# A change to a kernel

A Trainium2 kernel in Tile for eight cores. Each change is traced through the code before it is run; then its result is given, and at the end why.

## The inputs

From the reference program:

~~~python
D_MODEL = 1024
BATCH = 1
SEQ = 512
DEPTH = 1
HEAD_DIM = 64
N_HEADS_NSA = 8
N_KV_NSA = 2
GROUP_NSA = N_HEADS_NSA // N_KV_NSA
N_HEADS_FOX = 8
MIX_WIDTH = (N_HEADS_NSA + N_HEADS_FOX) * HEAD_DIM
NSA_Q_W = N_HEADS_NSA * HEAD_DIM
NSA_KV_W = N_KV_NSA * HEAD_DIM
FOX_W = N_HEADS_FOX * HEAD_DIM
PROJ_SIZES = (NSA_Q_W, NSA_KV_W, NSA_KV_W, NSA_KV_W, NSA_KV_W, NSA_KV_W, NSA_KV_W,
              3 * N_HEADS_NSA, FOX_W, FOX_W, FOX_W, N_HEADS_FOX)
IN_WIDTH = sum(PROJ_SIZES)
D_FF = 2816
D_PLE = 256
ROPE_THETA = 500000.0
ROT_DIM = HEAD_DIM // 4
CMP_BLOCK = 32
CMP_STRIDE = 16
CMP_HIDDEN = 256
SEL_BLOCK = 64
SEL_TOPK = 16
WINDOW = 512
NSA_Q_BLOCK = 32
FOX_Q_BLOCK = 128
FORCED_SCORE = 1e6
EPS = 1e-6
NEG = -1e30
kernel_name = 'hybrid_nsa_fox_macaron_ple'
~~~

## The kernel

This version passes the check below. Parts that the changes do not touch are left out, as marked.

~~~python
import numpy as np
import ml_dtypes
import concourse.bass as bass
from concourse import mybir
BF = mybir.dt.bfloat16
F16 = mybir.dt.float16
F32 = mybir.dt.float32
I32 = mybir.dt.int32
AF = mybir.ActivationFunctionType
ALU = mybir.AluOpType
AX = mybir.AxisListType
GROUPS = [list(range(8))]
EPS = 1e-6
SCHEDULE = """
G2:PE:
G0:PE:
zs2:DVE:
t12:DVE:
sq2:ACT:
t22:POOL:
rc:PE:4
zs0:DVE:
# ... lines 23 to 38 left out
re2:ACT:
ss1:PE:0
G3:PE:
re0:ACT:
kku:DVE:
rl1:ACT:
qk2:DVE:
hk:PE:4
re1:ACT:
kvu:DVE:
vp1:PE:1
kvl:DVE:
hv:PE:
vv1:ACT:
# ... lines 53 to 203 left out
def input_shard_spec():
    c = ("core_a", "core_b", "hbm")
    return {
        "ffn1_wg": (None, None, c), "ffn1_wu": (None, None, c), "ffn1_wd": (None, c, None),
        "ffn2_wg": (None, None, c), "ffn2_wu": (None, None, c), "ffn2_wd": (None, c, None),
        "p": (None, None, c, None),
    }
# ... lines 211 to 236 left out
def kernel(tc, ins, outs):
    nc = tc.nc
    EN = mybir.EngineType
    V, A, P, T, S = nc.vector, nc.scalar, nc.gpsimd, nc.tensor, nc.sync
# ... lines 241 to 246 left out
    with tc.sbuf_pool(name="wp", bufs=1) as wp, tc.sbuf_pool(name="sp", bufs=1) as sp, \
# ... lines 248 to 250 left out
        def psum(shape, dt=F32, bank=None):
            if bank is None:
                bank = rot[0]
                rot[0] = (rot[0] + 1) % 8
            return pp.tile(shape, dt, name="ps", tag=f"ps{bank}")
        def mm(o, l, r, start, stop):
            return T.matmul(o, l, r, start=start, stop=stop)
        x_sb = sp.tile([128, 4, 1024], BF, name="x_sb", tag="xsb")
        xv = ins["x"][0].rearrange("(t p) c -> p t c", p=128)
        def load_x(ts):
            for t in ts:
                S.dma_start(out=x_sb[:, t, :], in_=xv[:, t, :])
        ident = wp.tile([128, 128], BF, name="idbs")
        gf1 = wp.tile([128, 8], BF, name="gc_f1")
        load_x((0,))
        S.dma_start(out=ident[:], in_=idb_d[:, :])
        S.dma_start(out=gf1[:], in_=ins["ffn1_norm"][0, :].rearrange("(t p) -> p t", p=128))
        load_x((1,))
        ident = ident[:]
        cb = wp.tile([128, cb_np.shape[1]], BF, name="cb")
        negid, ones, cmask, triu, blk, qident = [cb[:, i * 128:(i + 1) * 128] for i in range(6)]
        mcq = cb[:, 768:892]
        def load_ffn(nm, chunks, dma, between=None):
            wg = wp.tile([128, 8, 352], BF, name=nm + "g")
            wu = wp.tile([128, 8, 352], BF, name=nm + "u", tag="fu")
            wd = wp.tile([128, 3, 1024], BF, name=nm + "d", tag="fd")
# ... lines 277 to 288 left out
        f1 = load_ffn("ffn1", 4, S.dma_start, between=lambda: load_x((2, 3)))
        S.dma_start(out=cb[:], in_=cb_d[:, :])
        x64 = wp.tile([64, 1024], BF, name="x64")
        S.dma_start(out=x64[:], in_=ins["x"][0][bass.ds(pid * 64, 64), :])
        def gain_cols(nm, dma=S.dma_start):
            g = wp.tile([128, 8], BF, name="gc_" + nm)
            dma(out=g[:], in_=ins[nm][0, :].rearrange("(t p) -> p t", p=128))
            return g
        gmix = gain_cols("mix_norm")
        w = ins["w_in"][0]
        win = wp.tile([128, 8, 708], BF, name="win")
        def wpiece(col, src, n):
            S.dma_start(out=win[:, :, col:col + n], in_=src.rearrange("(t p) c -> p t c", p=128))
        def kvsrc(i):
            return w[:, 512 + i * 128:512 + (i + 1) * 128][:, bass.ds((pid // 4) * 64, 64)]
# ... lines 304 to 316 left out
        c16 = wp.tile([128, c16_np.shape[1]], F16, name="c16")
        S.dma_start(out=c16[:], in_=c16_d[:, :])
        id16, perm, shift, shiftp = c16[:, 0:128], c16[:, 128:256], c16[:, 256:320], c16[:, 320:384]
        cos2, sin2 = c16[:, 384:896], c16[:, 896:1408]
        w1t = wp.tile([128, 2, 16, 256], BF, name="w1t", tag="w1")
        w1 = {"k": w1t[:, 0], "v": w1t[:, 1]}
        w1v_ = {s: ins[f"cmp_{s}_w1"][0].rearrange("(j p) c -> p j c", p=128) for s in "kv"}
        S.dma_start(out=w1["k"][:, 0:8], in_=w1v_["k"][:, 0:8])
        posn = wp.tile([16, 2, 128], BF, name="posn")
        for si, s in enumerate("kv"):
            S.dma_start(out=posn[:, si, :], in_=ins[f"cmp_pos_{s}"][0].rearrange("(j a) d -> j (a d)", a=2))
        gh = wp.tile([128, 3], BF, name="gh")
# ... lines 329 to 332 left out
        gkc = wp.tile([32, 64], BF, name="gkc")
        S.dma_start(out=gkc[0:31, :], in_=ins["k_norm_cmp"][0, :].partition_broadcast(31))
        bfg = wp.tile([128, 1], BF, name="bfg")
        S.dma_start(out=bfg[:], in_=ins["b_forget"][0, bass.ds(pid, 1)].partition_broadcast(128))
        NOSYNC = mybir.DependencyInfo(mybir.DependencyClass.NoSync, mybir.DependencyReason.DATA)
        tables = {"cur": None, "users": []}
        def preload(name):
            i = A.preload_act_table_set(name)
            for u in tables["users"]:
                tc.add_manual_dep(i.ins, u.ins.name, NOSYNC, reason="act table order")
            tables["cur"], tables["users"] = i, []
        def act(o, i_, func, **kw):
            i = A.activation(o, i_, func, **kw)
            if tables["cur"] is not None:
                tc.add_manual_dep(i.ins, tables["cur"].ins.name, NOSYNC, reason="act table order")
            tables["users"].append(i)
            return i
        def bc(ap, axis, shape):
            return ap.unsqueeze(axis).broadcast_to(shape)
        one32 = wp.tile([1, 1], F32, name="one32")
        P.memset(one32[:], 1.0)
        eps_t = wp.tile([128, 1], F32, name="eps_t")
        P.memset(eps_t[:], EPS)
        xfl = wp.tile([128, 1], F32, name="xfl")
        P.memset(xfl[:], 1e-4)
        def rsqrt(v, scale, shape):
            tg = f"rq{shape[0]}_{shape[1]}"
            y = tp.tile(shape, F32, name="rqy", tag=tg)
            act(y[:], v, AF.Ln, bias=eps_t[0:shape[0], :], scale=scale)
            act(y[:], y[:], AF.Exp, scale=-0.5)
            return y
        def scaled_and_ss(hps, gain, mat, odt=F32, between=None):
            ss = psum([128, 64])
            hg = tp.tile([128, 8, 64], odt, name="hg", tag="hg" if odt == F32 else "hgb")
            sq = tp.tile([128, 512], BF, name="sq")
            for c, (h, d0, n) in enumerate(hps):
                A.activation(sq[:, d0 * 64:(d0 + n) * 64], h, AF.Square)
                V.tensor_tensor(hg[:, d0:d0 + n, :], h.rearrange("p (d t) -> p d t", d=n), bc(gain[:, d0:d0 + n], 2, [128, n, 64]), op=ALU.mult)
                for d in range(d0, d0 + n):
                    mm(ss[:], mat, sq[:, d * 64:(d + 1) * 64], d == 0, d == 7)
                if between:
                    between(c, hg)
            return hg, ss
        def normed(hps, gain, odt, nm, mat=None, scale=1.0 / 1024, parts=(8,)):
            hg, ss = scaled_and_ss(hps, gain, ones if mat is None else mat)
            R = rsqrt(ss[:], scale, [128, 64])
            res = []
            d = 0
            for i, n in enumerate(parts):
                a = sp.tile([128, n, 64], odt, name=f"{nm}_{i}")
                V.tensor_tensor(a[:], hg[:, d:d + n, :], bc(R[:], 1, [128, n, 64]), op=ALU.mult)
                res.append(a)
                d += n
            return res
        AGP = (2, 2, 4)
        def gather(a, nm, row=None):
            nch = len(a)
            recv = [sp.tile([128, 8, a[c].shape[1] * 64], a[0].dtype, name=f"{nm}r{c}", tag=f"ag{c}") for c in range(nch)]
            rr = [] if row is None else [sp.tile([128, 8, 64], F32, name="row" + nm, tag="R1")]
            al = recv + rr
            with tc.collective(replica_groups=GROUPS, shared_outs=[r[:] for r in al], sems=len(al)) as cc:
                incs = [cc.remote_dma_broadcast_einops(al[c][:], a[c][:].rearrange("p d t -> p (d t)") if c < nch else row,
                                                       remote_sem=cc.sems[c], repeat="R p f -> S p R f") for c in range(len(al))]
                for c in range(len(al)):
                    cc.wait_inc(cc.sems[c], incs[c], acquire=[al[c][:]])
            aT = [recv[c][:, :, i * 64:(i + 1) * 64] for c in range(nch) for i in range(a[c].shape[1])]
            return (aT, rr[0][:].rearrange("p r t -> p (r t)")) if rr else aT
        def gather_row(row):
            r = sp.tile([128, 8, 64], F32, name="row", tag="R1")
            with tc.collective(replica_groups=GROUPS, shared_outs=[r[:]], sems=1) as cc:
                inc = cc.remote_dma_broadcast_einops(r[:], row, remote_sem=cc.sems[0], repeat="R p f -> S p R f")
                cc.wait_inc(cc.sems[0], inc, acquire=[r[:]])
            return r[:].rearrange("p r t -> p (r t)")
        FT = [128, 128, 96]
        def ffn(rhs, wts, resid, nm, colR, hooks, banks, then=None):
            wg, wu, wd = wts
            hid = sp.tile([128, 3, 512], BF, name=nm + "hid", tag="hid")
# ... lines 410 to 423 left out
            def glu(*halves):
                st = []
                for ft, h in halves:
# ... lines 427 to 429 left out
                    gr, th, ur, sl = [tp.tile([128, 256], F32, name=n)[0:m, :] for n in ("gr", "thh", "ur", "slh")]
# ... lines 431 to 437 left out
                    R = R[0:m, cs]
                    def one(gr=gr, g=g, R=R, th=th):
                        V.tensor_tensor(gr, g, R, op=ALU.mult)
                        act(th, gr, AF.Tanh, scale=0.5)
# ... lines 442 to 501 left out
            sr3 = sp.tile([128, 4, 8, 64], BF, name=nm + "sr3", tag="wo")
            send = [sp.tile([128, 8, 2, 64], BF, name=f"{nm}s{c}", tag=f"snd{c}")[:] for c in range(3)]
            send += [sr3[:, k].unsqueeze(2) for k in range(2)]
            recv = [sp.tile([128, 8, 128], BF, name=f"{nm}v{c}", tag=f"rcv{c}")[:] for c in range(3)] + [sr3[:, 2], sr3[:, 3]]
            RC = [(0, 2), (2, 2), (4, 2), (6, 1), (7, 1)]
            def down(o, d, ft, cs=slice(0, 512)):
                m = FT[ft]
                mm(o, wd[0:m, ft, d * 128:(d + 1) * 128], hid[0:m, ft, cs], ft == 0, ft == 2)
            def evac(d, o, r0=0, n=8):
                eng = A.copy if d % 2 == 0 or (n < 8 and r0 == 0) else V.tensor_copy
                c, j = (d // 2, d % 2) if d < 6 else (d - 3, 0)
                eng(send[c][:, r0:r0 + n, j, :], o.rearrange("p (r t) -> p r t", r=n))
# ... lines 514 to 540 left out
            def reduce(c):
                d0, n = RC[c]
                o = d0 % 2 * 64
                for r in range(8):
                    mm(hs[d0 // 2][:, o:o + n * 64], qident, recv[c][:, r, :], False, r == 7 and o + n * 64 == 128)
            more = then[0] if then else []
            with tc.collective(replica_groups=GROUPS, shared_outs=recv + more, sems=5 + len(more)) as cc:
                incs = [cc.remote_dma_broadcast_einops(recv[c], send[c].rearrange("p r n t -> p r (n t)"),
                                                       remote_sem=cc.sems[c], rearrange="R p S f -> S p R f") for c in range(5)]
                for c in range(5):
                    cc.wait_inc(cc.sems[c], incs[c], acquire=[recv[c]])
                    if then:
                        reduce(c)
# ... lines 554 to 562 left out
        def hilo(hs, nm):
            hi = sp.tile([128, 512], BF, name=nm + "hi")
            lo = sp.tile([128, 512], BF, name=nm + "lo")
            for h, d0, n in hs:
                sl = slice(d0 * 64, (d0 + n) * 64)
                A.copy(hi[:, sl], h)
                V.tensor_tensor(lo[:, sl], h, hi[:, sl], op=ALU.subtract)
            return [hi, lo]
        preload("natural_log_exp_and_others")
        warm = wp.tile([128, 640], BF, name="warm")
        P.memset(warm[:, 0:512], 0.0)
        P.memset(warm[:, 512:640], 1.0)
        def heat(n, w=512, bank=None):
            o = psum([128, 512], bank=bank)
            for _ in range(n):
                mm(o[:, 0:w], warm[:, 0:128], warm[:, 0:w], True, True)
        gf1f = wp.tile([128, 8], F32, name="gf1f")
        P.tensor_copy(gf1f[:], gf1[:])
        heat(3)
        xT = sp.tile([128, 8, 512], BF, name="xT", tag="xT")
        ssx = sp.tile([128, 2], F32, name="ssx")
        ssx2 = sp.tile([128, 2], F32, name="ssx2")
        fbanks = {(0, 0): 5, (1, 0): 6, (2, 0): 7, (0, 1): 0, (1, 1): 3, (2, 1): 4,
                  "down": (1, 2, 5, 6, 7, 0, 3, 1, 2), "h": (5, 6, 7, 0)}
        def trans(ts=(0, 1), banks=((1, 2), (3, 4))):
# ... lines 588 to 600 left out
        def sumsq(t):
            junk = tp.tile([128, 1024], BF, name="junk", tag="sl")
            A.activation(junk[:], x_sb[:, t, :], AF.Square, accum_out=ssx[:, t:t + 1] if t < 2 else ssx2[:, t - 2:t - 1])
        def row01():
            sumsq(1)
            junk = tp.tile([128, 1024], BF, name="junkv", tag="hg")
# ... lines 607 to 611 left out
            rh = tp.tile([128, 2], BF, name="rh")
            rl = tp.tile([128, 2], F32, name="rl")
# ... lines 614 to 617 left out
        def trans23():
            rx = rsqrt(ssx2[:], 1.0 / 1024, [128, 2])
            preload("exp_and_others")
            for t in (2, 3):
                V.tensor_scalar(x_sb[:, t, :], x_sb[:, t, :], rx[:, t - 2:t - 1], None, op0=ALU.mult)
            trans((2, 3), ((1, 2), (3, 4)))
        drx = tp.tile([128, 2, 2, 128], BF, name="drx", tag="th")
        R1 = sp.tile([128, 256], F32, name="R1", tag="R1")
        def rowR():
            rp = psum([128, 256], bank=0)
            for k in range(2):
                mm(rp[:], warm[:, 512:640], drx[:, k].rearrange("p a b -> p (a b)"), k == 0, k == 1)
            A.copy(R1[:], rp[:])
        xs = {n: sp.tile([64, 1], F32, name="xs" + n) for n in ("s", "r")}
        gm = sp.tile([128, 8, 64], F32, name="gm")
        xinv = sp.tile([128, 64], F32, name="xinv")
        xd = sp.tile([64, 64], BF, name="xd")
        xps = []
        def xscale(step):
            if step == 0:
                junk = tp.tile([128, 1024], BF, name="junk", tag="sl")
# ... lines 639 to 645 left out
            else:
                xp = psum([128, 64], bank=4)
                mm(xp[:], ones[0:64, :], xd[:], True, True)
                xps.append(xp)
                V.tensor_tensor(gm[:], bc(xp[:], 1, [128, 8, 64]), bc(gmix[:], 2, [128, 8, 64]), op=ALU.mult)
        xo = sp.tile([128, 512], BF, name="xo")
        kcp = {k: sp.tile([128, 16, 32], BF, name="kcp" + k) for k in ("k", "v")}
        def own_x():
            pt = psum([128, 8, 64], BF, bank=4)
            for d in range(8):
                T.transpose(pt[:, d, :], x64[:, d * 128:(d + 1) * 128], ident[0:64, 0:64])
            A.copy(xo[:], pt[:].rearrange("p d t -> p (d t)"))
        def pos_cols():
            pp_ = psum([128, 2, 16], BF, bank=3)
            for si, s in enumerate("kv"):
                T.transpose(pp_[:, si, :], posn[:, si, :], ident[0:16, 0:16])
            for si, s in enumerate("kv"):
                V.tensor_copy(kcp[s][:, :, 31], pp_[:, si, :])
        sq1 = tp.tile([128, 512], BF, name="sq1", tag="sq")
        a1, incs1, ss1 = [], [], []
        aG = [sp.tile([128, 8, 128], F16, name=f"a1r{c}", tag=f"ag{c}") for c in range(4)]
        rowG = sp.tile([128, 8, 64], F32, name="rowa1", tag="R1")
        al1 = [r[:] for r in aG] + [rowG[:]]
        def send1(c, src, cc):
            incs1.append(cc.remote_dma_broadcast_einops(al1[c], src, remote_sem=cc.sems[5 + c], repeat="R p f -> S p R f"))
        def a1_piece(c, hc, cc):
            h, d0, n = hc
            if not c:
                ss1.append(psum([128, 64], bank=2))
            a = sp.tile([128, n, 64], F16, name=f"a1_{c}")
            V.tensor_tensor(a[:], h.rearrange("p (d t) -> p d t", d=n), gm[:, d0:d0 + n, :], op=ALU.mult)
            A.activation(sq1[:, d0 * 64:(d0 + n) * 64], h, AF.Square)
            a1.append(a)
            send1(c, a[:].rearrange("p d t -> p (d t)"), cc)
            if c:
                ss_part(c - 1)
        def ss_part(c):
            for d in (2 * c, 2 * c + 1):
                mm(ss1[0][:], ones, sq1[:, d * 64:(d + 1) * 64], d == 0, d == 7)
        def a1_row(cc):
            ss_part(3)
            Rh = rsqrt(ss1[0][:], 1.0 / 1024, [128, 64])
            V.tensor_tensor(Rh[:], Rh[:], xinv[:], op=ALU.mult)
            send1(4, Rh[:], cc)
            for c in range(5):
                cc.wait_inc(cc.sems[5 + c], incs1[c], acquire=[al1[c]])
        h1 = ffn([xT[:, d, :] for d in range(8)], f1, [xo], "f1", lambda h: None if h else R1, (trans, row01, trans23, rowR, own_x, xscale), fbanks,
                 (al1, a1_piece, a1_row))
        aT = [aG[d // 2][:, :, d % 2 * 64:(d % 2 + 1) * 64] for d in range(8)]
        Rrow = rowG[:].rearrange("p r t -> p (r t)")
        rot[0] = 4
        h1hl = [sp.tile([128, 512], BF, name="h1" + x) for x in ("hi", "lo")]
        for h, d0, n in h1:
            sl = slice(d0 * 64, (d0 + n) * 64)
            A.copy(h1hl[0][:, sl], h)
            V.tensor_tensor(h1hl[1][:, sl], h, h1hl[0][:, sl], op=ALU.subtract)
        cosA = wp.tile([128, 512], F16, name="cosA")
        sinA = wp.tile([128, 512], F16, name="sinA")
        P.tensor_copy(cosA[0:64, :], cos2[0:64, :])
        P.memset(cosA[64:128, :], 1.0)
        P.tensor_copy(sinA[0:64, :], sin2[0:64, :])
        P.memset(sinA[64:128, :], 0.0)
        ghf = sp.tile([128, 3], F32, name="ghf")
        P.tensor_scalar(ghf[:, 0:1], gh[:, 0:1], 0.125, None, op0=ALU.mult)
        P.tensor_copy(ghf[:, 1:2], gh[:, 1:2])
        P.memset(ghf[64:128, 2:3], 1.0)
        P.tensor_copy(ghf[0:64, 2:3], gh[0:64, 2:3])
        ctab = wp.tile([128, 3, 512], F16, name="ctab")
        stab = wp.tile([128, 3, 512], F16, name="stab")
        for g in range(3):
            V.tensor_scalar(ctab[:, g, :], (cosA[:] if g < 2 else cos2), ghf[:, g:g + 1], None, op0=ALU.mult)
            V.tensor_scalar(stab[:, g, :], (sinA[:] if g < 2 else sin2), ghf[:, g:g + 1], None, op0=ALU.mult)
        bfc = sp.tile([128, 1], F32, name="bfc")
        P.tensor_copy(bfc[:], bfg[:])
        vv = sp.tile([128, 4, 3, 65], BF, name="vv")
        P.memset(vv[:, :, :, 64:65], 1.0)
        vcm = sp.tile([128, 65], BF, name="vcm")
        P.memset(vcm[:], 1.0)
        pcz = sp.tile([128, 512], BF, name="pcz")
        qf = sp.tile([128, 512], F16, name="qf")
        kcmT = sp.tile([128, 31], F16, name="kcmT")
        qkT = [sp.tile([128, 512], F16, name=f"qkT{g}") for g in range(3)]
        kz = sp.tile([128, 512], F16, name="kz")
        for z in (pcz[:], qf[:], kcmT[:], qkT[2][64:128, :], kz[64:128, :]):
            P.memset(z, 0.0)
        P.memset(qf[0:3, :], 16.0)
        RB = (1, 2, 3, 5, 4, 6, 7, 0)
        G = [psum([128, 512], bank=RB[g]) for g in range(4)]
        def proj(g, d):
            return mm(G[g][:].rearrange("p (a b) -> p a b", a=8), win[:, d, g * 128:(g + 1) * 128], aT[d], d == 0, d == 7)
        for gs in ((0, 1, 2), (3,)):
            for d in range(4):
                for g in gs:
                    proj(g, d)
        aF = sp.tile([128, 8, 512], F16, name="aF", tag="xT")
        for d in range(8):
            P.tensor_copy(aF[:, d, :].rearrange("p (r t) -> p r t", r=8), aT[d])
        behind = V.tensor_copy(sp.tile([128, 8], BF, name="behind")[:], aT[7][:, :, 0])
        SYNC = mybir.DependencyInfo(mybir.DependencyClass.Sync, mybir.DependencyReason.DATA)
        def gated(**kw):
            i = S.dma_start(**kw)
            tc.add_manual_dep(i.ins, behind.ins.name, SYNC, reason="load behind the exchange")
            return i
        w2 = {}
        gated(out=w1["k"][:, 8:16], in_=w1v_["k"][:, 8:16])
        gated(out=w1["v"], in_=w1v_["v"])
        for s in ("k", "v"):
            w2[s] = wp.tile([128, 2, 64], BF, name="w2" + s)
            gated(out=w2[s][:], in_=ins[f"cmp_{s}_w2"][0].rearrange("(j p) c -> p j c", p=128))
        gout = wp.tile([128, 8], BF, name="gout")
        gated(out=gout[0:64, :], in_=ins["out_norm_nsa"][0, :].rearrange("(r p) -> p r", p=64))
        gated(out=gout[64:128, :], in_=ins["out_norm_fox"][0, :].rearrange("(r p) -> p r", p=64))
        wo = sp.tile([128, 8, 1024], BF, name="wo", tag="wo")
        gated(out=wo[0:64], in_=ins["w_out"][0][0:512, :].rearrange("(r p) c -> p r c", p=64))
        gated(out=wo[64:128], in_=ins["w_out"][0][512:1024, :].rearrange("(r p) c -> p r c", p=64))
        gf2 = gain_cols("ffn2_norm", gated)
        f2 = load_ffn("ffn2", 1, gated)
        gpl = gain_cols("ple_gate_norm", gated)
        gpn = gain_cols("ple_norm", gated)
        wpp = wp.tile([128, 2, 1024], BF, name="wpp")
        gated(out=wpp[:], in_=ins["ple_w_proj"][0].rearrange("(t p) c -> p t c", p=128))
        p64 = wp.tile([64, 256], BF, name="p64")
        gated(out=p64[:], in_=ins["p"][0, 0])
        def gatherb(eng, s, lo, hi, src, first):
            for half in range(2):
                v = src[lo:hi, :].rearrange("p (n j two) -> p j n two", two=2, j=8)
                dst = kcp[s][lo:hi, 8 * half:8 * half + 8, 0:31]
                if eng is None:
                    R = Rrow[lo:hi, :].rearrange("p (n j two) -> p j n two", two=2, j=8)
                    V.tensor_tensor(dst, v[:, :, half:half + 31, first], R[:, :, half:half + 31, first], op=ALU.mult)
                else:
                    eng(dst, v[:, :, half:half + 31, first])
        tasks = {}
        def task(name, eng, us, deps, fn, alloc=None, frees=(), ready=0.0, alt=None):
            tasks[name] = dict(name=name, eng=eng, us=us, deps=list(deps), fn=fn, alloc=alloc, frees=list(frees), seq=len(tasks), ready=ready, alt=alt)
        ps_ = {}
        sb_ = {}
        def pst(name, shape, dt=F32):
            ps_[name] = psum(shape, dt, bank=tasks[name]["bank"])
            return ps_[name]
        shared = {"R0": "snd1", "R1": "snd2", "R2": "rcv1", "zs0": "rcv2"}
        def sbt(name, shape, dt=F32):
            sb_[name] = sp.tile(shape, dt, name=name, **({"tag": shared[name]} if name in shared else {}))
            return sb_[name]
        MMC = 0.000513
        def cp(name):
            return A.copy if tasks[name]["eng"] == "ACT" else V.tensor_copy
        for g in range(4):
            def f_g(g=g):
                for d in range(4, 8):
                    proj(g, d)
            task(f"G{g}", "PE", 1.05, [], f_g)
            if g == 3:
                break
            def f_zs(g=g):
                V.tensor_tensor(sbt(f"zs{g}", [128, 512], F16)[:], G[g][:], Rrow, op=ALU.mult)
            task(f"zs{g}", "DVE", 0.6, [f"G{g}"], f_zs, frees=[f"G{g}"])
            for nm, dt, tab in (("sq", BF, None), ("t1", F16, ctab), ("t2", F16, stab)):
                def f_m(g=g, nm=nm, dt=dt, tab=tab):
                    z = sb_[f"zs{g}"]
                    o = sbt(f"{nm}{g}", [128, 512], dt)
                    if tasks[f"{nm}{g}"]["eng"] == "ACT":
                        A.activation(o[:], z[:], AF.Square)
                    else:
                        (P if tasks[f"{nm}{g}"]["eng"] == "POOL" else V).tensor_tensor(o[:], z[:], z[:] if tab is None else tab[:, g, :], op=ALU.mult)
                task(f"{nm}{g}", "DVE", 0.335, [f"zs{g}"], f_m, alt=("ACT", 0.52) if tab is None else ("POOL", 1.4))
            def f_ss(g=g):
                mm(pst(f"ss{g}", [128, 512])[:], blk, sb_[f"sq{g}"][:], True, True)
            task(f"ss{g}", "PE", 0.27, [f"sq{g}"], f_ss, alloc="M")
            def f_ro(g=g):
                o = pst(f"ro{g}", [128, 512])
                mm(o[:], id16, sb_[f"t1{g}"][:], True, False)
                mm(o[:], perm, sb_[f"t2{g}"][:], False, True)
            task(f"ro{g}", "PE", 0.53, [f"t1{g}", f"t2{g}"], f_ro, alloc="M")
            def f_rl(g=g):
                act(sbt(f"R{g}", [128, 512])[:], ps_[f"ss{g}"][:], AF.Ln, bias=eps_t[:], scale=1.0 / 64)
            task(f"rl{g}", "ACT", 0.57, [f"ss{g}"], f_rl, frees=[f"ss{g}"])
            def f_re(g=g):
                act(sb_[f"R{g}"][:], sb_[f"R{g}"][:], AF.Exp, scale=-0.5)
            task(f"re{g}", "ACT", 0.52, [f"rl{g}"], f_re)
            def f_qk(g=g):
                m = 128 if g < 2 else 64
                V.tensor_tensor(qkT[g][0:m, :], ps_[f"ro{g}"][0:m, :], sb_[f"R{g}"][0:m, :], op=ALU.mult)
            task(f"qk{g}", "DVE", 0.6, [f"re{g}", f"ro{g}"], f_qk, frees=[f"ro{g}"])
        task("kzs", "DVE", 0.26, ["qk1"], lambda: (P if tasks["kzs"]["eng"] == "POOL" else V).tensor_copy(kz[0:64, :], qkT[1][0:64, :]), alt=("POOL", 0.55))
        task("qfz", "POOL", 0.55, ["qk0"], lambda: (P if tasks["qfz"]["eng"] == "POOL" else V).tensor_copy(qf[64:128, :], qkT[0][64:128, :]), alt=("DVE", 0.26))
        task("kfz", "POOL", 0.35, ["kzs"], lambda: P.memset(qkT[1][0:64, :], 0.0))
        def f_lo():
            o = pst("lo", [64, 512])
            mm(o[:], shift, sb_["t12"][:], True, False)
            mm(o[:], shiftp, sb_["t22"][:], False, True)
        task("lo", "PE", 0.72, ["t12", "t22"], f_lo, alloc="M")
        task("kku", "ACT", 0.52, ["ro2"], lambda: gatherb(cp("kku"), "k", 64, 128, ps_["ro2"], 1), frees=["ro2"], alt=("DVE", 0.65))
        task("kkl", "DVE", 0.65, ["lo"], lambda: gatherb(cp("kkl"), "k", 0, 64, ps_["lo"], 0), frees=["lo"], alt=("ACT", 0.52))
        task("kvu", "DVE", 0.65, ["G3"], lambda: gatherb(None, "v", 64, 128, G[3], 1), frees=["G3"])
        task("kvl", "DVE", 0.65, ["G3"], lambda: gatherb(None, "v", 0, 64, G[3], 0), frees=["G3"])
        def f_rc():
            o = pst("rc", [128, 4])
            for t in range(4):
                mm(o[:, t:t + 1], Rrow[0:1, t * 128:(t + 1) * 128], one32[0:1, :], True, True)
        task("rc", "PE", 0.4, [], f_rc, alloc="M")
        task("rcol", "DVE", 0.07, ["rc"], lambda: V.tensor_copy(sbt("rcol", [128, 4])[:], ps_["rc"][:]), frees=["rc"])
        gafl = sp.tile([128, 4, 4], F32, name="gafl")
        for c in range(2):
            def f_vp(c=c):
                z = pst(f"vp{c}", [128, 2, 196])
                for i in range(2):
                    t = 2 * c + i
                    for d in range(8):
                        mm(z[:, i, :], aF[:, d, t * 128:(t + 1) * 128], win[:, d, 512:708], d == 0, d == 7)
            task(f"vp{c}", "PE", 1.68, [], f_vp, alloc="M", ready=5.0)
            def f_gf(c=c):
                V.tensor_tensor(gafl[:, 2 * c:2 * c + 2, :], ps_[f"vp{c}"][:, :, 192:196], bc(sb_["rcol"][:, 2 * c:2 * c + 2], 2, [128, 2, 4]), op=ALU.mult)
            task(f"gf{c}", "DVE", 0.08, [f"vp{c}", "rcol"], f_gf, frees=[f"vp{c}"])
            def f_vv(c=c):
                for i in range(2):
                    t = 2 * c + i
                    A.activation(vv[:, t, :, 0:64], ps_[f"vp{c}"][:, i, 0:192].rearrange("p (a b) -> p a b", a=3), AF.Copy, scale=sb_["rcol"][:, t:t + 1])
            task(f"vv{c}", "ACT", 0.6, [f"vp{c}", "rcol"], f_vv, frees=[f"vp{c}"])
        def split3(x, nm, dt=BF):
            c3 = sbt(nm, [128, 4, 3], dt)
            res = sp.tile([128, 4], F32, name=nm + "r")
            P.tensor_copy(c3[:, :, 0], x)
            P.tensor_tensor(res[:], x, c3[:, :, 0], op=ALU.subtract)
            P.tensor_copy(c3[:, :, 1], res[:])
            P.tensor_tensor(c3[:, :, 2], res[:], c3[:, :, 1], op=ALU.subtract)
# ... lines 872 to 878 left out
        def f_cps():
            cps = pst("cps", [128, 4, 3])
            nl3 = sb_["nl3"]
            mm(cps[:], triu, nl3[:], True, False)
            for t in range(3):
                mm(cps[:, t + 1:4, :], ones, bc(nl3[:, t, :], 1, [128, 3 - t, 3]), False, t == 2)
        task("cps", "PE", 0.1, ["nl3"], f_cps, alloc="M")
        task("ncol", "DVE", 0.08, ["cps"], lambda: V.tensor_reduce(sbt("ncol", [128, 4])[:], ps_["cps"][:], axis=AX.X, op=ALU.add), frees=["cps"])
        task("c3", "POOL", 1.1, ["ncol"], lambda: (P.tensor_scalar(sb_["ncol"][:], sb_["ncol"][:], 1.0 / 16, None, op0=ALU.mult), split3(sb_["ncol"][:], "c3", F16)))
        def f_crp():
            o = pst("crp", [128, 4, 128], F16)
            for t in range(4):
                T.transpose(o[0:3, t, :], sb_["c3"][:, t, :], id16)
        task("crp", "PE", 0.46, ["c3"], f_crp, alloc="M")
        task("crow", "DVE", 0.33, ["crp", "kfz"], lambda: cp("crow")(qkT[1][0:3, :], ps_["crp"][0:3].rearrange("p a b -> p (a b)")), frees=["crp"], alt=("ACT", 0.48))
        def sigm(nm, src, shape, us, deps, frees=()):
            task(nm + "0", "DVE", us, deps, lambda: V.tensor_scalar(sbt(nm, shape)[:], src(), -40.0, None, op0=ALU.max), frees=frees)
            task(nm + "1", "ACT", us, [nm + "0"], lambda: act(sb_[nm][:], sb_[nm][:], AF.Exp, scale=-1.0))
            task(nm + "2", "ACT", us, [nm + "1"], lambda: act(sb_[nm][:], sb_[nm][:], AF.Ln, bias=1.0))
            task(nm + "3", "ACT", us, [nm + "2"], lambda: act(sb_[nm][:], sb_[nm][:], AF.Exp, scale=-1.0))
        sigm("sg", lambda: gafl[:, :, 0:3], [128, 4, 3], 0.1, ["gf0", "gf1"])
        nmx = sp.tile([128, 3, 4], F32, name="nmx")
        prs = sp.tile([128, 3, 1280], BF, name="prs", tag="xsb")
        pqs = [sp.tile([128, 1280], BF, name=f"pqs{k}", tag=tg) for k, tg in enumerate(("snd0", "rcv0", "hid"))]
        oab = sp.tile([128, 4, 2, 64], BF, name="oab")
        acc = sp.tile([128, 4, 64], F32, name="oacc")
# ... lines 905 to 909 left out
        OFF = [0, 128, 384, 768]
        merged = []
        def merge_tasks(u, dep):
            O = lambda: ps_["O" + u]
# ... lines 914 to 918 left out
            task("m1" + u, "DVE", 0.07, [dep], lambda: V.tensor_scalar(sbt("rc" + u, [128, 4])[:], O()[:, :, 64], 1e-30, None, op0=ALU.max))
            task("m2" + u, "DVE", 0.09, ["m1" + u], lambda: V.reciprocal(sb_["rc" + u][:], sb_["rc" + u][:]))
            task("m3" + u, "DVE", 0.07, ["m2" + u, "sg3"], lambda: V.tensor_tensor(sb_["rc" + u][:], sb_["sg"][:, :, k], sb_["rc" + u][:], op=ALU.mult))
            def f4():
                merged.append(u)
                r = bc(sb_["rc" + u][:], 2, [128, 4, 64])
                if len(merged) == 1:
                    V.tensor_tensor(acc[:], O()[:, :, 0:64], r, op=ALU.mult)
                else:
                    t2 = tp.tile([128, 4, 64], F32, name="t2m")
                    V.tensor_tensor(t2[:], O()[:, :, 0:64], r, op=ALU.mult)
                    if len(merged) == 2:
                        P.tensor_tensor(acc[:], acc[:], t2[:], op=ALU.add)
                    else:
                        V.tensor_tensor(oab[:, :, 0, :], acc[:], t2[:], op=ALU.add)
            task("m4" + u, "DVE", 0.5, ["m3" + u], f4, frees=["O" + u])
        for u in "swf":
            ui = units[u][2]
            for i in range(4):
# ... lines 938 to 941 left out
                def fA(u=u, i=i, n=n, key=key):
                    qT, kT, ui = units[u]
                    z = pst("A" + key, [128, 512])
                    mm(z[:, 0:n], qT[:, i * 128:(i + 1) * 128], kT[:, 0:n], True, False)
                    mm(z[:, n - 128:n], ident, cmask, False, True)
                task("A" + key, "PE", (n + 128) * MMC, ["qfz" if u == "f" else "qk0", {"s": "kzs", "w": "qk2", "f": "kfz"}[u]] + (["crow"] if u == "f" else []), fA, alloc="S")
                def fr(i=i, n=n, key=key, ui=ui):
                    V.tensor_reduce(nmx[:, ui, i:i + 1], ps_["A" + key][:, 0:n], axis=AX.X, op=ALU.max, negate=True)
                task("r" + key, "DVE", 0.067 + n * 0.00104, ["A" + key], fr)
                def fB(i=i, n=n, key=key, ui=ui, pr=pr):
                    act(pr, ps_["A" + key][:, 0:n], AF.Exp, bias=nmx[:, ui, i:i + 1])
                task("B" + key, "ACT", 0.145 + n * 0.000826, ["r" + key], fB, frees=["A" + key])
                def fC(i=i, key=key, pr=pr):
                    o = pst("C" + key, [128, 512], BF)
                    for j in range(i + 1):
                        T.transpose(o[:, j * 128:(j + 1) * 128], pr[:, j * 128:(j + 1) * 128], ident)
                task("C" + key, "PE", 0.067 * (i + 1), ["B" + key], fC, alloc="T")
                def fc(n=n, key=key, pq=pq):
                    cp("c" + key)(pq, ps_["C" + key][:, 0:n])
                task("c" + key, "DVE", 0.067 + n * 0.00052, ["C" + key], fc, frees=["C" + key], alt=("ACT", 0.05 + n * 0.00085))
                def fD(u=u, i=i, ui=ui, pq=pq):
                    if i == 0:
                        pst("O" + u, [128, 4, 65])
                    for j in range(i + 1):
                        mm(ps_["O" + u][:, i, :], pq[:, j * 128:(j + 1) * 128], vv[:, j, ui, :], j == 0, j == i)
                dn = "O" + u if i == 0 else "D" + key
                task(dn, "PE", 0.035 * (i + 1), ["c" + key, "vv0"] + (["vv1"] if i > 1 else []) + ([] if i == 0 else ["O" + u if i == 1 else f"D{u}{i - 1}"]), fD, alloc="O" if i == 0 else None)
            merge_tasks(u, f"D{u}3")
        for si, s in enumerate("kv"):
            def f_h(si=si, s=s):
                if si == 0:
                    pst("hk", [128, 4, 32])
                for m in range(2):
                    for j in range(16):
                        mm(ps_["hk"][:, si * 2 + m, :], w1[s][:, j, m * 128:(m + 1) * 128], kcp[s][:, j, :], j == 0, j == 15)
            task("h" + s, "PE", 0.8, [f"k{s}u", f"k{s}l"] + (["hk"] if si else []), f_h, alloc=None if si else "M", ready=(3.0, 6.3)[si])
        def f_hb():
            posb = sp.tile([128, 4, 1], F32, name="posb")
            V.tensor_copy(posb[:], ps_["hk"][:, :, 31:32])
            V.tensor_tensor(sbt("hb", [128, 4, 31])[:], ps_["hk"][:, :, 0:31], posb[:].broadcast_to([128, 4, 31]), op=ALU.add)
            gated(out=wp_late(), in_=ins["ple_w_gate"][0].rearrange("(t p) c -> p t c", p=128))
        wpg = []
        def wp_late():
            wpg.append(wp.tile([128, 8, 1024], BF, name="wpg", tag="w1"))
            return wpg[0][:]
        task("hb", "DVE", 0.4, ["hk", "hv"], f_hb, frees=["hk"])
        sigm("ht", lambda: sb_["hb"][:], [128, 4, 31], 0.2, ["hb"])
        task("hs", "POOL", 0.4, ["ht3"], lambda: P.tensor_tensor(sbt("hs", [128, 4, 31], BF)[:], sb_["ht"][:], sb_["hb"][:], op=ALU.mult))
        def f_cv():
            o = pst("cv", [32, 2, 64])
            for si, s in enumerate("kv"):
                for m in range(2):
                    mm(o[0:31, si, :], sb_["hs"][:, si * 2 + m, :], w2[s][:, m, :], m == 0, m == 1)
        task("cv", "PE", 0.35, ["hs"], f_cv, alloc="M")
        task("vcm", "ACT", 0.1, ["cv"], lambda: A.copy(vcm[0:31, 0:64], ps_["cv"][0:31, 1, :]), frees=["cv"])
        def f_kj():
            A.activation(sbt("kj", [32, 64])[0:31, :], ps_["cv"][0:31, 0, :], AF.Square, accum_out=sbt("ks", [32, 1])[0:31, :])
        task("kj", "ACT", 0.2, ["cv"], f_kj)
        task("kr1", "ACT", 0.19, ["kj"], lambda: act(sbt("kr", [32, 1])[0:31, :], sb_["ks"][0:31, :], AF.Ln, bias=eps_t[0:31, :], scale=1.0 / 64))
        task("kr2", "ACT", 0.1, ["kr1"], lambda: act(sb_["kr"][0:31, :], sb_["kr"][0:31, :], AF.Exp, scale=-0.5))
        task("kcn", "DVE", 0.2, ["kr2"], lambda: V.scalar_tensor_tensor(sbt("kcn", [32, 64], F16)[0:31, :], ps_["cv"][0:31, 0, :], sb_["kr"][0:31, :], gkc[0:31, :], op0=ALU.mult, op1=ALU.mult), frees=["cv"])
        task("kt", "PE", 0.25, ["kcn"], lambda: T.transpose(pst("kt", [64, 32], F16)[:, 0:31], sb_["kcn"][0:31, :], id16[0:31, 0:31]), alloc="M")
        task("ktc", "DVE", 0.08, ["kt"], lambda: V.tensor_copy(kcmT[0:64, :], ps_["kt"][:, 0:31]), frees=["kt"])
        def f_sc():
            sc = pst("sc", [128, 4, 31])
            mm(sc[:].rearrange("p a b -> p (a b)"), ident, mcq, True, False)
            for i in range(4):
                mm(sc[:, i, :], qkT[0][:, i * 128:(i + 1) * 128], kcmT[:], False, i == 3)
        task("sc", "PE", 0.2, ["ktc", "qk0"], f_sc, alloc="M")
        task("mx1", "DVE", 0.19, ["sc"], lambda: V.tensor_reduce(sbt("mxc", [128, 4, 1])[:].rearrange("p a b -> p (a b)"), ps_["sc"][:], axis=AX.X, op=ALU.max))
        task("mx2", "DVE", 0.07, ["mx1"], lambda: V.tensor_scalar(sb_["mxc"][:], sb_["mxc"][:], -1e29, None, op0=ALU.max))
        task("xc", "DVE", 0.2, ["mx2"], lambda: V.tensor_tensor(sbt("xc", [128, 4, 31])[:], ps_["sc"][:], sb_["mxc"][:].broadcast_to([128, 4, 31]), op=ALU.subtract), frees=["sc"])
        task("pcn", "ACT", 0.2, ["xc"], lambda: act(sbt("pcn", [128, 4, 31], BF)[:], sb_["xc"][:], AF.Exp))
        def f_ptc():
            o = pst("ptc", [32, 512], BF)
            for i in range(4):
                T.transpose(o[0:31, i * 128:(i + 1) * 128], sb_["pcn"][:, i, :], ident)
        task("ptc", "PE", 0.46, ["pcn"], f_ptc, alloc="M")
        task("pcc", "DVE", 0.33, ["ptc"], lambda: cp("pcc")(pcz[0:31, :], ps_["ptc"][0:31, :]), frees=["ptc"], alt=("ACT", 0.48))
        def f_oc():
            o = pst("Oc", [128, 4, 65])
            for i in range(4):
                mm(o[:, i, :], pcz[:, i * 128:(i + 1) * 128], vcm[:], True, True)
        task("Oc", "PE", 0.22, ["pcc", "vcm"], f_oc, alloc="O")
        merge_tasks("c", "Oc")
        for item in SCHEDULE.split():
            n, eng, bank = item.split(":")
            if n in tasks:
                assert eng == tasks[n]["eng"] or eng == tasks[n]["alt"][0]
                tasks[n]["eng"] = eng
                tasks[n]["bank"] = RB[int(bank)] if bank else None
        pTt = sp.tile([128, 2, 64], BF, name="pTt")
        last = max(k for k, x in enumerate(SCHEDULE.split()) if x[0] == "H")
# ... lines 1035 to 1049 left out
        oT = sp.tile([128, 8, 64], BF, name="oT")
# ... lines 1051 to 1056 left out
        gpnh = sp.tile([128, 8], F32, name="gpnh")
# ... lines 1058 to 1060 left out
        om = sp.tile([128, 8, 64], BF, name="om")
        with tc.collective(replica_groups=GROUPS, shared_outs=[om[:]], sems=1) as cc:
            inc = cc.remote_dma_broadcast_einops(om[:], oT[:], remote_sem=cc.sems[0], rearrange="R p S f -> S p R f")
            cc.wait_inc(cc.sems[0], inc, acquire=[om[:]])
        mhg, mss = scaled_and_ss([(om[:].rearrange("p a b -> p (a b)"), 0, 8)], gout, blk)
        Rm = rsqrt(mss[:], 1.0 / 512, [128, 64])
        Re = rsqrt(ess[:], 1.0 / 1024, [128, 64])
        mx = []
        for k in range(2):
            mx.append(sp.tile([128, 4, 64], F16, name=f"mx{k}"))
            V.tensor_tensor(mx[k][:], mhg[:, 4 * k:4 * k + 4, :], bc(Rm[:], 1, [128, 4, 64]), op=ALU.mult)
        e = sp.tile([128, 8, 64], F32, name="e_0")
        heat(5, bank=3)
        h2, a2 = [], []
        ss2 = psum([128, 64], bank=7)
        sq2 = tp.tile([128, 512], BF, name="sq")
        def ss_add(c):
            h, d0, n = h2[c]
            for d in range(d0, d0 + n):
                mm(ss2[:], ones, sq2[:, d * 64:(d + 1) * 64], d == 0, d == 7)
        d0 = 0
        for c, n in enumerate(AGP):
# ... lines 1083 to 1090 left out
            a = sp.tile([128, n, 64], BF, name=f"a2_{c}")
# ... lines 1092 to 1099 left out
        def send_row():
            ss_add(2)
            R2 = rsqrt(ss2[:], 1.0 / 1024, [128, 64])
            R2row.append(gather_row(R2[:]))
            h2hl.extend(hilo(h2, "h2"))
            V.tensor_tensor(e[:], ehg[:], bc(Re[:], 1, [128, 8, 64]), op=ALU.mult)
# ... lines 1106 to 1109 left out
        CH = [(0, 1), (1, 1), (2, 2), (4, 2), (6, 2)]
# ... lines 1111 to 1121 left out
        def zr(c):
            n = CH[c][1]
            z = sp.tile([128, n, 64], F32, name=f"zr{c}")
            V.tensor_tensor(z[:], zgs[c][:], bc(R3[:], 1, [128, n, 64]), op=ALU.mult)
            act(z[:], z[:], AF.Tanh, scale=0.5)
            E1.append(z)
        oss = [sp.tile([64, n * 128], BF, name=f"os{c}") for c, (d0, n) in enumerate(CH)]
        ges = {}
        def ge(c):
            d0, n = CH[c]
            ges[c] = tp.tile([128, n, 64], F32, name=f"ge{n}")
            V.scalar_tensor_tensor(ges[c][:], E1[c][:], 1.0, e[:, d0:d0 + n, :], op0=ALU.add, op1=ALU.mult)
        def fin(c):
            d0, n = CH[c]
            of = tp.tile([128, n * 64], BF, name=f"of{n}")
            o = d0 % 2 * 64
            V.tensor_tensor(of[:], ges[c][:].rearrange("p a b -> p (a b)"), h3[d0 // 2][0][:, o:o + n * 64], op=ALU.add)
            pt = psum([64, n, 128], BF, bank=(6, 7, 5, 6, 7)[c])
            for d in range(n):
                T.transpose(pt[:, d, :], of[:, d * 64:(d + 1) * 64], ident)
            A.copy(oss[c][:], pt[:].rearrange("p a b -> p (a b)"))
        for f, c in ((zr, 0), (zr, 1), (zr, 2), (zr, 3), (ge, 0), (ge, 1), (fin, 0), (fin, 1), (zr, 4), (ge, 2), (fin, 2), (ge, 3), (fin, 3), (ge, 4), (fin, 4)):
            f(c)
        ogt = [sp.tile([64, 8, 256], BF, name=f"og{k}", tag=("snd0", "rcv0", "xsb", "ag2")[k]) for k in range(4)]
        ogs = [ogt[d0 // 2][:, :, d0 % 2 * 128:(d0 % 2 + n) * 128] for d0, n in CH]
        nc_ = len(CH)
        with tc.collective(replica_groups=GROUPS, shared_outs=ogs, sems=nc_) as cc:
            incs = [cc.remote_dma_broadcast_einops(ogs[c], oss[c][:], remote_sem=cc.sems[c], repeat="R p f -> S p R f") for c in range(nc_)]
            for c in range(nc_):
                cc.wait_inc(cc.sems[c], incs[c], acquire=[ogs[c]])
        for k in range(4):
            S.dma_start(out=outr[:, :, k * 256:(k + 1) * 256], in_=ogt[k][:])
~~~

## The check

Each version is built for the chip and then run in the instruction-level simulator with its race detector on. The run must end, and the outputs must be finite and agree with the reference within bounds. A version can fail by a data race, a semaphore race, a deadlock, NaN or inf, wrong values, a read of memory that it has not written, or a refusal by the build. The simulator fills memory that was never written with NaN and refuses most reads of bytes that still belong to an earlier tile. Tile gives a tile its slot at its first write; tiles of one tag take their slots in the order in which the code first writes them, while other ready work may be reordered; a deadlock over slots is found when the kernel is built.

## Change 1, to the kernel above

~~~diff
--- before.py
+++ after.py
@@ -12,6 +12,10 @@
 GROUPS = [list(range(8))]
 EPS = 1e-6
 SCHEDULE = """
+Ga2:PE:
+Ga0:PE:
+Ga1:PE:
+Ga3:PE:
 G2:PE:
 G0:PE:
 zs2:DVE:
@@ -656,18 +660,37 @@
                 T.transpose(pt[:, d, :], x64[:, d * 128:(d + 1) * 128], ident[0:64, 0:64])
             A.copy(xo[:], pt[:].rearrange("p d t -> p (d t)"))
         def pos_cols():
-            pp_ = psum([128, 2, 16], BF, bank=3)
+            pp_ = psum([128, 2, 16], BF, bank=4)
             for si, s in enumerate("kv"):
                 T.transpose(pp_[:, si, :], posn[:, si, :], ident[0:16, 0:16])
             for si, s in enumerate("kv"):
                 V.tensor_copy(kcp[s][:, :, 31], pp_[:, si, :])
+        cosA = wp.tile([128, 512], F16, name="cosA")
+        sinA = wp.tile([128, 512], F16, name="sinA")
+        P.tensor_copy(cosA[0:64, :], cos2[0:64, :])
+        P.memset(cosA[64:128, :], 1.0)
+        P.tensor_copy(sinA[0:64, :], sin2[0:64, :])
+        P.memset(sinA[64:128, :], 0.0)
+        ghf = sp.tile([128, 3], F32, name="ghf")
+        P.memset(ghf[64:128, 2:3], 1.0)
+        ctab = wp.tile([128, 3, 512], F16, name="ctab")
+        stab = wp.tile([128, 3, 512], F16, name="stab")
+        def table(n):
+            if n == 0:
+                V.tensor_scalar(ghf[:, 0:1], gh[:, 0:1], 0.125, None, op0=ALU.mult)
+                V.tensor_copy(ghf[:, 1:2], gh[:, 1:2])
+                V.tensor_copy(ghf[0:64, 2:3], gh[0:64, 2:3])
+            g = (2, 0, 1)[n // 2]
+            dst, src = ((ctab, cosA[:] if g < 2 else cos2), (stab, sinA[:] if g < 2 else sin2))[n % 2]
+            V.tensor_scalar(dst[:, g, :], src, ghf[:, g:g + 1], None, op0=ALU.mult)
         sq1 = tp.tile([128, 512], BF, name="sq1", tag="sq")
-        a1, incs1, ss1 = [], [], []
-        aG = [sp.tile([128, 8, 128], F16, name=f"a1r{c}", tag=f"ag{c}") for c in range(4)]
+        a1, incs1, ss1, behind = [], [], [], []
+        aG = [sp.tile([128, 2, 8, 64], F16, name=f"a1r{c}", tag=f"ag{c}") for c in range(4)]
         rowG = sp.tile([128, 8, 64], F32, name="rowa1", tag="R1")
         al1 = [r[:] for r in aG] + [rowG[:]]
         def send1(c, src, cc):
-            incs1.append(cc.remote_dma_broadcast_einops(al1[c], src, remote_sem=cc.sems[5 + c], repeat="R p f -> S p R f"))
+            pat = "R p d t -> S p d R t" if c < 4 else "R p f -> S p R f"
+            incs1.append(cc.remote_dma_broadcast_einops(al1[c], src, remote_sem=cc.sems[5 + c], repeat=pat))
         def a1_piece(c, hc, cc):
             h, d0, n = hc
             if not c:
@@ -675,8 +698,10 @@
             a = sp.tile([128, n, 64], F16, name=f"a1_{c}")
             V.tensor_tensor(a[:], h.rearrange("p (d t) -> p d t", d=n), gm[:, d0:d0 + n, :], op=ALU.mult)
             A.activation(sq1[:, d0 * 64:(d0 + n) * 64], h, AF.Square)
+            for n in ((), (0, 1), (2,), (3, 4))[c]:
+                table(n)
             a1.append(a)
-            send1(c, a[:].rearrange("p d t -> p (d t)"), cc)
+            send1(c, a[:], cc)
             if c:
                 ss_part(c - 1)
         def ss_part(c):
@@ -687,11 +712,13 @@
             Rh = rsqrt(ss1[0][:], 1.0 / 1024, [128, 64])
             V.tensor_tensor(Rh[:], Rh[:], xinv[:], op=ALU.mult)
             send1(4, Rh[:], cc)
+            behind.append(V.tensor_copy(sp.tile([128, 8], BF, name="behind")[:], aG[2][:, 0, :, 0]))
+            table(5)
             for c in range(5):
                 cc.wait_inc(cc.sems[5 + c], incs1[c], acquire=[al1[c]])
         h1 = ffn([xT[:, d, :] for d in range(8)], f1, [xo], "f1", lambda h: None if h else R1, (trans, row01, trans23, rowR, own_x, xscale), fbanks,
                  (al1, a1_piece, a1_row))
-        aT = [aG[d // 2][:, :, d % 2 * 64:(d % 2 + 1) * 64] for d in range(8)]
+        aT = [aG[d // 2][:, d % 2].rearrange("p r t -> p (r t)") for d in range(8)]
         Rrow = rowG[:].rearrange("p r t -> p (r t)")
         rot[0] = 4
         h1hl = [sp.tile([128, 512], BF, name="h1" + x) for x in ("hi", "lo")]
@@ -699,22 +726,6 @@
             sl = slice(d0 * 64, (d0 + n) * 64)
             A.copy(h1hl[0][:, sl], h)
             V.tensor_tensor(h1hl[1][:, sl], h, h1hl[0][:, sl], op=ALU.subtract)
-        cosA = wp.tile([128, 512], F16, name="cosA")
-        sinA = wp.tile([128, 512], F16, name="sinA")
-        P.tensor_copy(cosA[0:64, :], cos2[0:64, :])
-        P.memset(cosA[64:128, :], 1.0)
-        P.tensor_copy(sinA[0:64, :], sin2[0:64, :])
-        P.memset(sinA[64:128, :], 0.0)
-        ghf = sp.tile([128, 3], F32, name="ghf")
-        P.tensor_scalar(ghf[:, 0:1], gh[:, 0:1], 0.125, None, op0=ALU.mult)
-        P.tensor_copy(ghf[:, 1:2], gh[:, 1:2])
-        P.memset(ghf[64:128, 2:3], 1.0)
-        P.tensor_copy(ghf[0:64, 2:3], gh[0:64, 2:3])
-        ctab = wp.tile([128, 3, 512], F16, name="ctab")
-        stab = wp.tile([128, 3, 512], F16, name="stab")
-        for g in range(3):
-            V.tensor_scalar(ctab[:, g, :], (cosA[:] if g < 2 else cos2), ghf[:, g:g + 1], None, op0=ALU.mult)
-            V.tensor_scalar(stab[:, g, :], (sinA[:] if g < 2 else sin2), ghf[:, g:g + 1], None, op0=ALU.mult)
         bfc = sp.tile([128, 1], F32, name="bfc")
         P.tensor_copy(bfc[:], bfg[:])
         vv = sp.tile([128, 4, 3, 65], BF, name="vv")
@@ -732,19 +743,11 @@
         RB = (1, 2, 3, 5, 4, 6, 7, 0)
         G = [psum([128, 512], bank=RB[g]) for g in range(4)]
         def proj(g, d):
-            return mm(G[g][:].rearrange("p (a b) -> p a b", a=8), win[:, d, g * 128:(g + 1) * 128], aT[d], d == 0, d == 7)
-        for gs in ((0, 1, 2), (3,)):
-            for d in range(4):
-                for g in gs:
-                    proj(g, d)
-        aF = sp.tile([128, 8, 512], F16, name="aF", tag="xT")
-        for d in range(8):
-            P.tensor_copy(aF[:, d, :].rearrange("p (r t) -> p r t", r=8), aT[d])
-        behind = V.tensor_copy(sp.tile([128, 8], BF, name="behind")[:], aT[7][:, :, 0])
+            return mm(G[g][:], win[:, d, g * 128:(g + 1) * 128], aT[d], d == 0, d == 7)
         SYNC = mybir.DependencyInfo(mybir.DependencyClass.Sync, mybir.DependencyReason.DATA)
         def gated(**kw):
             i = S.dma_start(**kw)
-            tc.add_manual_dep(i.ins, behind.ins.name, SYNC, reason="load behind the exchange")
+            tc.add_manual_dep(i.ins, behind[0].ins.name, SYNC, reason="load behind the exchange")
             return i
         w2 = {}
         gated(out=w1["k"][:, 8:16], in_=w1v_["k"][:, 8:16])
@@ -794,12 +797,16 @@
             def f_g(g=g):
                 for d in range(4, 8):
                     proj(g, d)
-            task(f"G{g}", "PE", 1.05, [], f_g)
+            def f_ga(g=g):
+                for d in range(4):
+                    proj(g, d)
+            task(f"Ga{g}", "PE", 1.05, [], f_ga, ready=1.5 if g == 3 else 0.0)
+            task(f"G{g}", "PE", 1.05, [f"Ga{g}"], f_g, ready=1.3)
             if g == 3:
                 break
             def f_zs(g=g):
                 V.tensor_tensor(sbt(f"zs{g}", [128, 512], F16)[:], G[g][:], Rrow, op=ALU.mult)
-            task(f"zs{g}", "DVE", 0.6, [f"G{g}"], f_zs, frees=[f"G{g}"])
+            task(f"zs{g}", "DVE", 0.6, [f"G{g}"], f_zs, frees=[f"G{g}"], ready=2.6)
             for nm, dt, tab in (("sq", BF, None), ("t1", F16, ctab), ("t2", F16, stab)):
                 def f_m(g=g, nm=nm, dt=dt, tab=tab):
                     z = sb_[f"zs{g}"]
@@ -837,13 +844,13 @@
         task("lo", "PE", 0.72, ["t12", "t22"], f_lo, alloc="M")
         task("kku", "ACT", 0.52, ["ro2"], lambda: gatherb(cp("kku"), "k", 64, 128, ps_["ro2"], 1), frees=["ro2"], alt=("DVE", 0.65))
         task("kkl", "DVE", 0.65, ["lo"], lambda: gatherb(cp("kkl"), "k", 0, 64, ps_["lo"], 0), frees=["lo"], alt=("ACT", 0.52))
-        task("kvu", "DVE", 0.65, ["G3"], lambda: gatherb(None, "v", 64, 128, G[3], 1), frees=["G3"])
-        task("kvl", "DVE", 0.65, ["G3"], lambda: gatherb(None, "v", 0, 64, G[3], 0), frees=["G3"])
+        task("kvu", "DVE", 0.65, ["G3"], lambda: gatherb(None, "v", 64, 128, G[3], 1), frees=["G3"], ready=2.6)
+        task("kvl", "DVE", 0.65, ["G3"], lambda: gatherb(None, "v", 0, 64, G[3], 0), frees=["G3"], ready=2.6)
         def f_rc():
             o = pst("rc", [128, 4])
             for t in range(4):
                 mm(o[:, t:t + 1], Rrow[0:1, t * 128:(t + 1) * 128], one32[0:1, :], True, True)
-        task("rc", "PE", 0.4, [], f_rc, alloc="M")
+        task("rc", "PE", 0.4, [], f_rc, alloc="M", ready=2.6)
         task("rcol", "DVE", 0.07, ["rc"], lambda: V.tensor_copy(sbt("rcol", [128, 4])[:], ps_["rc"][:]), frees=["rc"])
         gafl = sp.tile([128, 4, 4], F32, name="gafl")
         for c in range(2):
@@ -852,8 +859,8 @@
                 for i in range(2):
                     t = 2 * c + i
                     for d in range(8):
-                        mm(z[:, i, :], aF[:, d, t * 128:(t + 1) * 128], win[:, d, 512:708], d == 0, d == 7)
-            task(f"vp{c}", "PE", 1.68, [], f_vp, alloc="M", ready=5.0)
+                        mm(z[:, i, :], aT[d][:, t * 128:(t + 1) * 128], win[:, d, 512:708], d == 0, d == 7)
+            task(f"vp{c}", "PE", 1.68, [], f_vp, alloc="M", ready=1.3)
             def f_gf(c=c):
                 V.tensor_tensor(gafl[:, 2 * c:2 * c + 2, :], ps_[f"vp{c}"][:, :, 192:196], bc(sb_["rcol"][:, 2 * c:2 * c + 2], 2, [128, 2, 4]), op=ALU.mult)
             task(f"gf{c}", "DVE", 0.08, [f"vp{c}", "rcol"], f_gf, frees=[f"vp{c}"])
@@ -974,7 +981,7 @@
                 for m in range(2):
                     for j in range(16):
                         mm(ps_["hk"][:, si * 2 + m, :], w1[s][:, j, m * 128:(m + 1) * 128], kcp[s][:, j, :], j == 0, j == 15)
-            task("h" + s, "PE", 0.8, [f"k{s}u", f"k{s}l"] + (["hk"] if si else []), f_h, alloc=None if si else "M", ready=(3.0, 6.3)[si])
+            task("h" + s, "PE", 0.8, [f"k{s}u", f"k{s}l"] + (["hk"] if si else []), f_h, alloc=None if si else "M", ready=(6.0, 9.2)[si])
         def f_hb():
             posb = sp.tile([128, 4, 1], F32, name="posb")
             V.tensor_copy(posb[:], ps_["hk"][:, :, 31:32])
~~~

### Trace

1. Hunks in order.
 - SCHEDULE: four new PE items, Ga2, Ga0, Ga1, Ga3, placed at the head.
 - `pos_cols`: PSUM bank 3 becomes 4.
 - Table block: cosA, sinA, ghf, ctab and stab move above the first ffn. The ghf arithmetic goes from Pool to DVE, inside `table(n)`.
 - aG: [128, 8, 128] becomes [128, 2, 8, 64], tags ag0 to ag3. `send1` gets a new pattern for c < 4.
 - `a1_piece`: calls `table` and sends `a[:]` in 3-D.
 - `a1_row`: adds the `behind` copy of aG[2] and `table(5)` before the wait loop.
 - aT: contiguous 512-column views. The old table block is removed.
 - `proj` loses its split view. The inline first-half matmuls, aF (tag xT) and the old `behind` are removed. `gated` uses `behind[0]`.
 - Tasks Ga/G, new `ready` values, and vp reading aT in place of aF.

2. Schedule items. Is every new name a task with a legal engine? `task(f"Ga{g}", "PE", ...)` runs for g = 0..3, before `if g == 3: break`. `item.split(":")` on "Ga2:PE:" gives an empty bank, so None, and `f_ga` never calls `pst`. The assertion holds because eng is PE. All four Ga items precede G2 and G0, so d = 0..3 is issued before d = 4..7 for each G. The group opens at d == 0 and ends at d == 7, as before. The G tiles sit in banks 1, 2, 3 and 5, one group per bank, so no `first_mm` crosses groups. Closed.

3. `pos_cols` in bank 4. Its output is [128, 2, 16] bf16, 64 bytes in one bank. `own_x` and `xp` use ps4 too, and `xps.append(xp)` keeps `xp` for some reader. The call of `pos_cols` is not printed, nor are lines 639 to 645. The three are tiles of one tag, taken in written order, and the printed `V.tensor_copy(kcp[s][:, :, 31], pp_[:, si, :])` ends this one's use. Nothing printed gives a fault.

4. Tables: are all the bytes written before `table` reads them? Trips: c=0 gives none, c=1 gives n=0,1, c=2 gives 2, c=3 gives 3,4, and `a1_row` gives 5. With `(2, 0, 1)[n // 2]`, n=0,1 fill ctab and stab for g=2, n=2,3 for g=0, n=4,5 for g=1: all six. At n == 0 columns 0 and 1 of ghf are written for 128 rows, column 2 for rows 0:64. Rows 64:128 of column 2 come from `P.memset(ghf[64:128, 2:3], 1.0)`. cosA and sinA each get both halves from Pool, out of c16, whose load stands earlier. The operands are SBUF tensors and a [128, 1] fp32 scalar, legal for VectorE. Closed.

5. The loop variable: `for n in (...)[c]` rebinds n in `a1_piece`. Does a later line use the old n? `a`, the gm slice and the sq1 slice all stand above the loop. Below it are only `a1.append(a)`, `send1(c, a[:], cc)` and `ss_part(c - 1)`. Harmless.

6. New exchange layout. The source is [128, 2, 64] (p d t), and the destination [128, 2, 8, 64] reads as p, d, R, t, which is "S p d R t". Four chunks of two d each cover d = 0..7. Elements: 2·64·8 = 1024 per partition, as before. The row, c = 4, keeps its old pattern against [128, 8, 64]. Then `aG[d // 2][:, d % 2].rearrange("p r t -> p (r t)")` is 512 contiguous columns with rank r at r*64. For d=0 this is aG[0][:, 0], for d=3 aG[1][:, 1], for d=7 aG[3][:, 1]. G's column order r, t matches Rrow. The layouts agree.

7. Without aF, `f_vp` reads `aT[d][:, t * 128:(t + 1) * 128]`: t=0 covers ranks 0 and 1, t=3 ranks 6 and 7. aF held the same columns. F16 operands of 128 × 128 and 128 × 196 are legal. The next ag tiles come from later gathers, written after vp in program order. Closed.

8. `a1_row`. Added line: `behind.append(V.tensor_copy(sp.tile([128, 8], BF, name="behind")[:], aG[2][:, 0, :, 0]))`. Question: what orders this read after the arrival of aG[2]? The writers of aG[2] are the broadcasts of eight cores: `repeat="R p d t -> S p d R t"` lets rank R write block R on every destination core. The copy reads `[:, 0, :, 0]`, one element from each of the eight blocks, seven of them written by other cores.

9. The wait for those writes is `cc.wait_inc(cc.sems[5 + c], incs1[c], acquire=[al1[c]])` at c = 2. It is the third trip of the loop that follows both the copy and `table(5)`. At the copy, program order holds only the collective's opening and `send1(0..4)` for these buffers. In the old code `behind` came after `h1 = ffn(...)`, so after the collective and the five acquires of `al1`. The move takes that wait away.

10. Could another dependency cover it? Within the same collective the recv pieces go `cc.wait_inc(cc.sems[c], incs[c], acquire=[recv[c]])` first and then `reduce(c)`, which reads recv[c]. So availability is expressed by the acquire. A local dependence on this core's own `send1(2, ...)` could at most order the read after the local send. It says nothing about when rank 5 has written block 5 here. The Trainium skill's DMA page states that the completion semaphore is the ordering a kernel author has, and that only its full count means that the data has landed.

11. Could elapsed time close it? Before the copy DVE does the piece-3 product, tables 3 and 4, and the Rh product that waits on rsqrt. Chunk 2 may well have landed by then, so finite data can be seen. That is timing, not an order. If it has not landed, the blocks are bytes not yet written. The printed code shows no earlier ag2 tile.

12. Does an unused result excuse it? The `behind` tile's values feed nothing; only its instruction name is used, in `tc.add_manual_dep(i.ins, behind[0].ins.name, SYNC, ...)`. Outputs therefore stay numerically right, and no NaN from it spreads into an output. The race detector judges the accesses, not the use of the value.

13. Semaphores. `cc.sems[5 + c]` is still incremented by chunk c and waited on once, with the increment returned by its own send. The row is index 9, inside `sems=5 + len(more)` = 10. Nothing is shared. Is there a deadlock? The copy stands before the waits and awaits no later DVE work; the gated loads depend on it one way. No cycle.

14. Remaining hunks: `ready` values change task data only, and gates on `behind[0]` are appended before any `gated` call. SBUF loses aF as a tile. Tables first written earlier, with bufs=1 names of their own, displace no tag.

15. Forecast. Schedule, layout, tables and aT come out consistent. The open fault is DVE's read of aG[2] ahead of the only printed acquire for the remote writes that fill it. The expected first report is a data race between that copy and the peers' broadcasts. A complaint about unwritten bytes is second, since it needs chunk 2 to be late. What remains uncertain is whether the builder attaches an arrival wait to reads of a shared output.

Verdict before the run: it fails with a data race (chance of passing: 27 in 100).

### Result

The version failed with a data race.

~~~text
concourse.bass_interp.WorkerRaceCondition: Worker process crashed during simulation: 1 (exit code 1), 2 (exit code 1), 3 (exit code 1), 4 (exit code 1), 5 (exit code 1), 6 (exit code 1), 7 (exit code 1), 8 (exit code 1)
Worker 1 raised bass_rust.RaceCondition: Multi-core race on a1r2_211: prior op issued by core 7, current op issued by core 0 (detected on core 0)
READ(a1r2_211) without proper synchronization with prior op WRITE(a1r2_211) that updates collective_7_88 to 2, but this READ only waited on collective_7_88 >= 0.
Prior Instruction I-584 :  PL RemoteDMABroadcastHostgenTriggerAnt wait:S[DVE_88]>=47 out=[dt.float16@a1r2_211_set:[[1024, 128], [1, 1024]]] in=[dt.float16@a1_2_580_set:[[128, 128], [1, 128]]] contiguous_bytes=128 remote_sem=108 remote_sem_name=collective_7_88 local_sem_update=SyncUpdate(sync_type='semaphore', id=123, ant_name='DMAHOSTGEN0_88', update_mode='sem-add-imm', update_value=16, update_reg=None) src_stride_d=0 src_stride_i=262144 src_stride_j=128 dst_stride_s=128 dst_stride_i=262144 dst_stride_j=1024 dim_i=128 dim_j=2 dst_shared=False cce=0 cce_dtype=0 replica_group_size=8 port_peer_on [cut]
Current Instruction I-621 : DVE TensorCopy wait:S[DMAHOSTGEN0_88]>=48 out=[dt.bfloat16@behind_620_set:[[8, 128], [1, 8]]] in=[dt.float16@a1r2_211_set:[[1024, 128], [64, 8]]]  update:S[DVE_88]++1 layer=timed_kernel
Prior Instruction Traceback:
File "kernel.py", line 719, in kernel
h1 = ffn([xT[:, d, :] for d in range(8)], f1, [xo], "f1", lambda h: None if h else R1, (trans, row01, trans23, rowR, own_x, xscale), fbanks,
File "kernel.py", line 559, in ffn
then[1](min(c, 3), res[min(c, 3)], cc)
File "kernel.py", line 704, in a1_piece
send1(c, a[:], cc)
File "kernel.py", line 693, in send1
incs1.append(cc.remote_dma_broadcast_einops(al1[c], src, remote_sem=cc.sems[5 + c], repeat=pat))
~~~

## Trying a fix

Steps 8 to 10 found it. Current I-621 is the `behind` copy on core 0; its only printed wait, DMAHOSTGEN0_88 >= 48, is on local send progress. Prior I-584 is core 7's write of a1r2_211, counted in collective_7_88, of which the copy waited for 0.

~~~diff
--- before.py
+++ after.py
@@ -713,8 +713,8 @@
             V.tensor_tensor(Rh[:], Rh[:], xinv[:], op=ALU.mult)
             send1(4, Rh[:], cc)
-            behind.append(V.tensor_copy(sp.tile([128, 8], BF, name="behind")[:], aG[2][:, 0, :, 0]))
             table(5)
             for c in range(5):
                 cc.wait_inc(cc.sems[5 + c], incs1[c], acquire=[al1[c]])
+            behind.append(V.tensor_copy(sp.tile([128, 8], BF, name="behind")[:], aG[2][:, 0, :, 0]))
         h1 = ffn([xT[:, d, :] for d in range(8)], f1, [xo], "f1", lambda h: None if h else R1, (trans, row01, trans23, rowR, own_x, xscale), fbanks,
                  (al1, a1_piece, a1_row))
~~~

The copy now follows the declaration whose `acquire` names aG[2], so it waits for all eight senders' counts. The declarations themselves hold no engine, and every send precedes them, so no cycle is added. The gated loads still hang on chunk 2. The remaining risk is a second fault behind the first, in bank 4 around the left-out call of `pos_cols` or in the layout and table moves, which the trace found consistent. That risk is modest. Chance of passing: 84 in 100.

The patched version passed the check.

The run confirms that the copy's place ahead of the declaration was the fault; it does not prove the other hunks one by one, and the patched version was not run on a chip. The patch cures it: the copy now waits for chunk 2's arrival. It gives up only the copy's place ahead of `table(5)`, so in the code that table now stands ahead of the copy on which the gated loads depend. Moving the five declarations above the copy, with `table(5)` left after it, would keep that place.

## Why change 1 failed

As used here, a `wait_inc` executes nothing by itself; this core's reads and writes of the acquired buffer wait for its count only if they come later in the code. The DMA page of the Trainium skill states that only the full count means that the data has landed. Before the change, the copy stood after the whole first `ffn`, and so after every acquire of that exchange.

On a chip only the checker objects: the copied values feed nothing, only the instruction's name is used, and an early copy would merely release the gated loads sooner.

The trace in hindsight. The forecast was right, and steps 8 to 10 decided it. Two details are false, and neither touches the verdict. Step 7 calls both matmul operands F16, but `win` is a BF tile, so the 128 × 196 operand is bf16. Step 4 says that cosA and sinA get both halves out of c16, but only rows 0:64 are copied from it; rows 64:128 are set by `P.memset`. Step 15's doubt whether the builder attaches an arrival wait to any read is settled: it does not before the acquire. Steps 3 and 14 rested partly on left-out lines and on totals not formed; the patched version keeps those edits and passes. The second-ranked complaint, unwritten bytes, did not appear.

To carry over. When a read of a collective's receive buffer is moved, check that the `wait_inc` acquiring that buffer is declared earlier in the code, even if the value read is used only as an ordering marker.
